# A change to a kernel

A Trainium2 kernel in raw Bass. Each change is traced through the code before it is run; then its result is given, and at the end why.

## The inputs

From the reference program:

~~~python
D_MODEL = 1024
BATCH = 1
SEQ = 256
DEPTH = 1
CHUNK = 64
SG_BLOCK = 128
A_WIDTH = 1024
A_GROUPS = 8
A_GROUP_DIM = A_WIDTH // A_GROUPS
B_WIDTH = 1024
B_GROUPS = 8
CONV_WIDTH = 3
D_FF = 4 * D_MODEL
N_BRANCHES = 2
EPS = 1e-6
IN_COLS = 2 * A_WIDTH + 3 * B_WIDTH + N_BRANCHES * D_MODEL
D_MIX = D_MODEL
D_MLSTM = D_MIX // 2
D_MOBA = D_MIX - D_MLSTM
MLSTM_HEADS = 4
MLSTM_HEAD_DIM = D_MLSTM // MLSTM_HEADS
MLSTM_CHUNK = 64
CONV_WIDTH_2 = 4
MOBA_HEADS = 8
MOBA_HEAD_DIM = D_MOBA // MOBA_HEADS
MOBA_BLOCK = 256
MOBA_TOPK = 3
MOBA_Q_CHUNK = 32
N_GROUPS = 4
EXPERTS_PER_GROUP = 8
N_EXPERTS = N_GROUPS * EXPERTS_PER_GROUP
EXPERT_TOPK = 2
D_EXPERT = 512
MOE_ROW_BLOCK = 256
IN_COLS_2 = 4 * D_MLSTM + 2 * MLSTM_HEADS + 3 * D_MOBA
_drawn_inputs = setup_inputs
def setup_inputs(seed=0):
    out = dict(first_inputs(seed))
    for name, value in second_inputs(seed + 1).items():
        if name != "x":
            out[name + "_2"] = value
    return out
def setup_inputs(seed=0):
    import zlib
    import numpy as np
    out = dict(_drawn_inputs(seed))
    spreads = {}
    factors = {'b_gate': 8.0,
     'b_ada_2': 2.906,
     'g_norm1_2': 8.0,
     'b_conv_2': 8.0,
     'g_mlstm_head_2': 8.0,
     'g_norm2_2': 5.031,
     'b_router_group_2': 8.0,
     'b_router_expert_2': 8.0,
     'g_final_2': 2.86}
    for name, (base, spread) in spreads.items():
        noise = np.random.default_rng([zlib.crc32(name.encode()), seed]).standard_normal(out[name].shape)
        drawn = base * np.exp(spread * noise) if base else spread * noise
        out[name] = __import__('jax').numpy.asarray(drawn.astype(out[name].dtype))
    for name, factor in factors.items():
        out[name] = (out[name] * factor).astype(out[name].dtype)
    return out
~~~

## The kernel

This version passes the check below. Parts that the changes do not touch are left out, as marked.

~~~python
import numpy as np
import concourse.bass as bass
from concourse import mybir
DT = mybir.dt
F32 = DT.float32
F32R = DT.float32r
I32 = DT.int32
U32 = DT.uint32
ACT = mybir.ActivationFunctionType
ALU = mybir.AluOpType
AX = mybir.AxisListType.X
EPS = 1e-6
D = 1024
BIG = 1.0e30
FAR = 4096.0
NE = 32
SLOTS = 64
NOV = 8
RAW = 6
RING = 3
LATE = 96
PIECED = (0, 1)
# ... lines 23 to 29 stand in the diff
for _n, _w in (("g_mix", 8), ("g_nf", 8), ("g2", 8), ("g_ff", 8), ("g1", 8), ("b_s", 8), ("conv", 24), ("conv2", 32),
# ... lines 31 to 33 left out
NVEC = _at
CST = {}
_at = 0
for _n, _w in WIDTHS:
    CST[_n] = _at
    _at += _w
NCST = _at
CW = dict(WIDTHS)
W_IN_ORDER = (2, 3, 0, 1, 6, 7, 8, 9, 4, 5, 10, 11, 12, 13)
QK, VM, OM, GT, QA, KA, VA = 0, 1024, 1536, 2048, 2056, 2568, 3080
TURNED = {"x": 0, "a": 4, "z": 8, "b": 12, "m": 16, "f": 20, "x2": 24, "mix": 28, "x3": 30}
SPLIT = {"h": 0, "a": 8, "c": 12, "m": 16, "f": 20, "n": 28, "mx": 44}
X_AT = {"1": 0, "2": 4, "3": 8, "4": 12}
ST_AT = {"1": 0, "2": 2}
# ... lines 48 to 54 stand in the diff
OUT = {"ml0": 1, "av0": 2, "av1": 3, "ml1": 4}
# ... lines 56 to 59 left out
        self.i, self.kind, self.src, self.chunks, self.info = i, kind, src, chunks, info
        self.nth = nth
        self.raw, self.before = raw, before
        self.loaded = before.loaded + 16 if before else 16 if i else 0
# ... lines 64 to 69 left out
class Kit:
    def __init__(self, nc, A, out):
# ... lines 72 to 113 stand in the diff
        self.x = slot("x", 0, [128, 2, 1024])
# ... lines 115 to 141 left out
        self.ch = slot("ch", 8, [128, 8, 256], F32R)
# ... lines 143 to 149 stand in the diff
        self.zh = [slot(f"zh{k}", 1, [128, 4, 256], F32R, 4096 * k) for k in range(2)]
# ... lines 151 to 174 left out
        self.mix = slot("mix", 10, [128, 2, 1024])
# ... lines 176 to 183 left out
        self.gx = slot("gx", 1, [128, 512], F32, 4608)
# ... lines 185 to 206 stand in the diff
    def V(self, n, k, rows=slice(0, 128)):
        return self.vec[rows, VEC[n] + k:VEC[n] + k + 1]
    def stat(self, k, n=1):
        return self.st[:, k:k + n]
    def ring(self, n):
        return n % RING if n < FIRST2 else RING if n == FIRST2 else (n - 1) % RING
# ... lines 213 to 216 left out
    def order_weights(self):
        A, self.halves, self.of, n_ada = self.A, [], {"mm": [], "ada": []}, [0]
        self.piece_of, self.in_raw = {}, {}
        def add(kind, src, chunks, info=None):
            i = len(self.halves)
            raw = i % RAW if i < LATE else i % (RAW // 2)
# ... lines 223 to 263 left out
        self.experts = []
        self.n_static = 0
        def expert(j, w, k, src):
            self.piece_of[j, w, k] = len(self.experts)
# ... lines 268 to 276 stand in the diff
                    one(j, "gu", k)
                if j > 0:
                    one(j - 1, "d", 0)
# ... lines 280 to 310 stand in the diff
        return (self.S[f"first{c // 2}"], 16) if h.i == 0 else (self.S[f"raw{h.raw}"], h.loaded)
    def hidden(self, j):
        return self.HL if j in (NE - 1, NE + NOV - 1) else self.HT
# ... lines 314 to 317 left out
    def parted(self, j):
        return j if j < NE else j - 1
# ... lines 320 to 335 stand in the diff
            misc[0] += 1
        def pair(name, n, sem, value):
            use(name, (2 * (n % 2), sem, value - 1), (2 * (n % 2) + 1, sem, value))
# ... lines 339 to 421 left out
        def block_uses(base, n):
# ... lines 423 to 425 left out
            for j in range(base, base + n + 1):
                p = j // 4 + 1
                gathers = j % 4 == 3 and 4 * p < base + n
                if j < base + n:
                    use(f"gu{j}", (j % 2, "GU", j + 1))
# ... lines 431 to 437 stand in the diff
                    use(f"gat{p}_{q}", ((j + 1) % 2, f"xt{q % 2}", 4 * p + q // 2 * 2 + 2))
# ... lines 439 to 443 left out
def pe_program(e, K):
    S, raw, whi, wlo, bank, C = K.S, K.raw, K.whi, K.wlo, K.bank, K.C
    def free(use):
        for sem, value in K.before[use]:
            e.wait_ge(sem, value)
    def turn(use, src, k):
# ... lines 450 to 459 left out
        elif n in PIECED or c == 0:
            e.wait_ge(S[side], n + 1)
    def dense_half(n, xh, xl, hf, banks, start, stop, ready=None, each=None):
# ... lines 463 to 482 left out
    def dense(use, n, xh, xl, ready=None, mid=None):
# ... lines 484 to 491 left out
        for hf in range(2):
# ... lines 493 to 508 left out
    def dense_turned(use, n, xh, xl, ready=None, mid=None, each=None):
        free(use)
        b = K.at[use]
        for hf in range(2):
# ... lines 513 to 536 left out
        for hf in range(2):
# ... lines 538 to 556 left out
    for _ in range(2):
# ... lines 558 to 620 left out
    def ff2_half(p, hf, n, ts, qs=(0, 1)):
# ... lines 622 to 684 left out
        for k, (row, sem, value) in enumerate((("i", "F", 2), ("w0", "E", 1))):
# ... lines 686 to 789 left out
    def last(t, g, chunks=range(4), h=None):
# ... lines 791 to 851 left out
# ... lines 852 to 864 stand in the diff
                e.wait_ge(S["tl"], 3)
            b = K.at[f"gat{p}_{q}"][0]
# ... lines 867 to 874 left out
        def turn_p(p):
# ... lines 876 to 888 stand in the diff
            if hf == 0:
                free(f"gu{j}")
            for q in (2 * hf, 2 * hf + 1):
# ... lines 892 to 901 left out
                m.then_inc(S["eused"], 1)
                if between:
                    between(q)
# ... lines 905 to 913 stand in the diff
                free(f"down{j}")
                e.wait_ge(S["hf"], j + 1)
            b, HT = K.at[f"down{j}"][0], K.hidden(j)
            for hf in halves:
                i = K.piece_of[j, "d", hf]
                for c in range(2):
                    if i == K.n_static - 1 and c == 0:
                        e.wait_ge(S["first0"], 32)
# ... lines 922 to 933 stand in the diff
            else:
# ... lines 935 to 941 stand in the diff
# ... lines 942 to 949 left out
        for j in range(base + 1, base + n - 1):
            gate_up(j, 0)
            p = j // 4 + 1
            gathers = j % 4 == 3 and 4 * p < base + n
# ... lines 954 to 978 left out
        down(j, (0, 1))
# ... lines 980 to 991 stand in the diff
        h = K.mm[n]
        e.wait_ge(S[f"raw{h.raw}"], h.loaded)
        if K.left(n):
            e.wait_ge(S["used"], K.left(n))
# ... lines 996 to 1002 left out
    def two(b):
        return b[:, :].rearrange("p (c t) -> p c t", c=2)
    def squares(src, k, junk, scale=1.0):
        e.activation(junk, src, ACT.Square, scale=scale, accum_out=stat(k)).then_inc(S["sq"], 1)
    def root(nth, k, w=2):
# ... lines 1008 to 1027 left out
    def leave(use, p, dst, o, fn, done, scaled=True):
# ... lines 1029 to 1350 left out
    def blocks(base, n):
        def turned_p(p):
            b = K.at[f"turn{p}"][0]
# ... lines 1354 to 1377 stand in the diff
                e.wait_ge(S["comb"], j)
            for q in range(2):
                r = slice(64 * q, 64 * q + 64)
                e.activation(K.Y[q][r, :], K.at[f"down{j}"][0][r, :], ACT.Copy).then_inc(S["yh"], 1)
# ... lines 1382 to 1399 left out
        count = None
# ... lines 1401 to 1420 left out
    count = blocks(0, NE)
# ... lines 1422 to 1441 left out
def dve_program(e, K):
    S, raw, whi, wlo, bank, C, V, stat = K.S, K.raw, K.whi, K.wlo, K.bank, K.C, K.V, K.stat
# ... lines 1444 to 1479 left out
    def inv_rms(nth, k, n, w=2):
# ... lines 1481 to 1645 left out
# ... lines 1646 to 1652 stand in the diff
        e.tensor_copy(K.gws[:, :, o], K.gw[:, :, i_]).then_inc(S["gw_s"], 1)
        e.wait_ge(S["gw_s"], 2 * k + 1)
        e.tensor_tensor(K.gws[:, :, l_], K.gw[:, :, i_], K.gws[:, :, o].bitcast(F32), ALU.subtract).then_inc(S["gw_s"], 1)
# ... lines 1656 to 1712 left out
        e.tensor_scalar(K.diag[:, t, :], C("ident"), stat(22 + t), None, ALU.mult).then_inc(S["diag"], 1)
# ... lines 1714 to 1810 left out
        e.tensor_tensor(d, d, C("pen_st").unsqueeze(1).broadcast_to([128, 4, 128]), ALU.add).then_inc(S["pen"], 1)
# ... lines 1812 to 1855 left out
    def heads(t):
        k, b = 40 + 16 * t, K.at[f"ml{t}"]
        e.wait_ge(S["out_mm"], OUT[f"ml{t}"])
        for n in range(2):
            if n:
                e.wait_ge(S["mden"], 4 * t + 2)
            for i in range(2):
                d, s_ = b[i][:, 0:258].rearrange("p (h d) -> p h d", h=2)[:, :, 128], stat(k + 2 * i, 2)
                if n:
                    ins = e.scalar_tensor_tensor(out=s_, in0=d, scalar=-1.0, in1=s_, op0=ALU.mult, op1=ALU.max)
                else:
                    ins = e.tensor_tensor(s_, d, K.ecol[:, t, 2 * i:2 * i + 2], ALU.max)
# ... lines 1868 to 1871 left out
        for i in range(2):
            e.tensor_tensor(K.mix[:, t, 256 * i:256 * i + 256].rearrange("p (h d) -> p h d", h=2),
                            b[i][:, 0:258].rearrange("p (h d) -> p h d", h=2)[:, :, 0:128],
                            stat(k + 2 * i, 2).unsqueeze(2).broadcast_to([128, 2, 128]), ALU.mult).then_inc(S["mnum"], 1)
    probs_turned(0)
    lo(86)
# ... lines 1878 to 1884 stand in the diff
    e.tensor_reduce(K.wrq[:, :], K.wrp[:, :, :].rearrange("p c n -> p n c"), AX, ALU.add).then_inc(S["router"], 1)
# ... lines 1886 to 1946 left out
    def normed_lo(t, o=slice(0, 1024)):
        e.wait_ge(S["rs"], 9 + t)
# ... lines 1949 to 1955 stand in the diff
# ... lines 1956 to 1961 left out
    for h in range(2):
        e.wait_ge(S["turned"], TURNED["x3"] + 4 + h)
        e.tensor_copy(K.h2T[:, 4 + 2 * h:6 + 2 * h, 128:256],
                      K.at["x3T11"][h][:, 256 * h:256 * h + 256].rearrange("p (c s) -> p c s",
# ... lines 1966 to 1972 stand in the diff
# ... lines 1973 to 1976 left out
    n_rt = [0]
    def step(ins):
        n_rt[0] += 1
        ins.then_inc(S["rt"], 1)
        e.wait_ge(S["rt"], n_rt[0])
    def wide(ap, n):
        return ap.broadcast_to([128, 2, n])
    def issue(ins):
        n_rt[0] += 1
        ins.then_inc(S["rt"], 1)
        return n_rt[0]
    G, E_, top, at = lg[:, :, 0:4], lg[:, :, 4:36], K.top, K.top_at
# ... lines 1989 to 1999 left out
        issue(e.scalar_tensor_tensor(out=T1[:, t, :].rearrange("p (g n) -> p g n", g=4),
                                     in0=rs[:, t, 4:8].unsqueeze(2).broadcast_to([128, 4, 8]), scalar=-BIG,
                                     in1=E_[:, t, :].rearrange("p (g n) -> p g n", g=4), op0=ALU.mult, op1=ALU.add))
# ... lines 2003 to 2032 left out
    cnt = K.cnt
    n_cn = [0]
    def counted(ins):
        n_cn[0] += 1
        ins.then_inc(S["cn"], 1)
        e.wait_ge(S["cn"], n_cn[0])
# ... lines 2039 to 2065 stand in the diff
                e.wait_ge(S["turnP"], 2 * p)
            for t in range(2):
                src = rank[:, t, 4 * p - base:4 * p - base + 4].unsqueeze(2).broadcast_to([128, 4, SLOTS])
                e.tensor_tensor(K.PP[:, t, :, :], io4, src, ALU.is_equal).then_inc(S["PP"], 1)
        def gathered(p, q):
# ... lines 2071 to 2073 left out
            for c in range(2):
# ... lines 2075 to 2078 left out
                                        K.ada_cols[:, 16 + k:17 + k], ALU.mult, ALU.add)
# ... lines 2080 to 2094 stand in the diff
            e.scalar_tensor_tensor(out=(K.YS if whole else b)[:, :], in0=b[:, :], scalar=K.wsl[:, j % 4:j % 4 + 1],
                                   in1=K.gate2q[:, :], op0=ALU.mult, op1=ALU.mult).then_inc(S["ys"], 1)
            for q in range(0 if whole else 2):
                r, other = slice(64 * q, 64 * q + 64), slice(64 - 64 * q, 128 - 64 * q)
                e.wait_ge(S["yh"], 2 * K.parted(j) + q + 1)
                e.tensor_tensor(K.Y[q][other, :], b[r, :], K.Y[q][r, :].bitcast(F32), ALU.subtract).then_inc(S["yl"], 1)
# ... lines 2101 to 2106 left out
            weigh(0)
# ... lines 2108 to 2159 stand in the diff
        e.tensor_tensor(K.fin[:, t, 512 * n:512 * n + 512], K.at[f"moe{2 * t + n}"][0][:, :],
                        K.gfb[:, 512 * n:512 * n + 512], ALU.mult).then_inc(S["fin"], 1)
# ... lines 2162 to 2182 left out
def pool_program(e, K):
    S, A = K.S, K.A
# ... lines 2185 to 2188 left out
        elif g in (8, 9):
            e.wait_ge(S["m"], 4)
        elif g in (6, 7):
# ... lines 2192 to 2223 left out
        ada_col(g)
# ... lines 2225 to 2231 stand in the diff
        e.wait_ge(S["ada_st"], 8 * g + 8)
        e.partition_all_reduce(out, K.acc(g)[:, :], 128, bass.bass_isa.ReduceOp.add).then_inc(S["ada_rows"], 1)
# ... lines 2234 to 2256 left out
def sp_program(e, K):
    S, A = K.S, K.A
    def load(h):
# ... lines 2260 to 2266 left out
        if o:
            if o.kind == "mm":
                e.wait_ge(S["lo"], o.nth + 1)
# ... lines 2270 to 2311 stand in the diff
def build_two_blocks(nc, A, out):
    K = Kit(nc, A, out)
# ... lines 2314 to 2319 left out
def constants():
# ... lines 2321 to 2327 stand in the diff
    c[:, CST["iota64"]:CST["iota64"] + 64] = np.arange(64)[None] - FAR
# ... lines 2329 to 2335 left out
def lay_out(inputs):
# ... lines 2337 to 2342 left out
    vecs = np.concatenate([by_part(i["norm_mix_g"]), by_part(i["norm_final_g"]), by_part(i["g_norm2_2"]), by_part(i["norm_ff_g"]), by_part(i["g_norm1_2"]),
                           i["b_s"][0].T, by_part(i["conv_w"]), by_part(i["w_conv_2"]), by_part(i["b_conv_2"]),
# ... lines 2345 to 2354 stand in the diff
    arrays["w_sT"] = np.ascontiguousarray(i["w_s"][0].transpose(2, 0, 1))
# ... lines 2356 to 2358 left out
    A = {k: nc.dram_tensor(f"in_{k}", a.shape, F32, kind="ExternalInput").ap() for k, a in arrays.items()}
    out = nc.dram_tensor("out_0", (1, 256, 1024), F32, kind="ExternalOutput").ap()
    return A, out
# ... lines 2362 to 2368 stand in the diff
    r = _run(nc, [{f"in_{k}": a for k, a in arrays.items()}], core_ids=[0])
    return r.results[0]["out_0"]
~~~

## The check

Each version is built for the chip and then run in the instruction-level simulator with its race detector on. The run must end, and the outputs must be finite and agree with the reference within bounds. A version can fail by a data race, a semaphore race, a deadlock, NaN or inf, wrong values, a read of memory that it has not written, or a refusal by the build. The simulator fills memory that was never written with NaN and refuses most reads of bytes that still belong to an earlier tile.

## Change 1, to the kernel above

~~~diff
--- before.py
+++ after.py
@@ -23,7 +23,15 @@
 FIRST2 = 72
 MSC = 128 ** -0.5
 ASC = 64 ** -0.5
-WIDTHS = (("ident", 128), ("ident2", 64), ("lt", 128), ("pen_ts", 128), ("pen_st", 128), ("iota64", 64),
+SCRATCH = 2048
+UNITS = ("new0", "new1", "raw3", "raw4", "raw5", 12, 3, 7, 4, 2, "wlo1", 5, 6, 8, 9, "raw0", "raw1", "raw2", 10, "whi0",
+         "wlo0", "whi1", 0, 1, 11, "whi2", "wlo2")
+EBUFS = ("new0", "new1", "raw3", "raw4", "raw5", 12, 3, 7, 4, 2, 9, "raw0", "raw1", "raw2", 10, "whi0", "wlo0", "whi1",
+         "wlo1", 5, 6, 8)
+EARLY = (36, 40)
+SINGLE = 6
+PAIRED = 44
+WIDTHS = (("ident", 128), ("lt", 128), ("pen_ts", 128), ("pen_st", 128), ("iota64", 64),
           ("iota32", 32), ("ones", 128))
 VEC = {}
 _at = 0
@@ -48,7 +56,7 @@
 COUNTED = 25
 ROUTER = {"sum": 2, "a2c": 3, "wrs": 4, "br": 5}
 ROUTE = {"rank": 1, "over": 2}
-RT = {"max": 1, "mask": 15, "rank": 16, "gap": 19, "weights": 26}
+RT = {"max": 1, "mask": 15, "rank": 16, "gap": 19, "TW": 29}
 CONV0 = {"1": 0, "2": 8}
 CONV = {"1": 0, "2": 16}
 MIX = {"s": 0, "m": 2}
@@ -72,42 +80,48 @@
         self.A, self.out, self.nc = A, out, nc
         self.S = Sems(nc)
         self.bank = [nc.alloc_psum_tensor(f"bank{i}", [128, 512], F32) for i in range(8)]
-        base = 16512
-        slots = base + (RAW + 2 * RING) * 8192
-        rest = [slots + 13 * 8192]
+        base = SCRATCH + 128
+        rest = [base + 8192 * len(UNITS)]
+        place = {u: base + 8192 * k for k, u in enumerate(UNITS)}
+        assert place[1] - place[0] == place[6] - place[5] == place[9] - place[8] == 8192
         def slot(name, k, shape, dt=F32, off=0):
             n = int(np.prod(shape[1:])) * 4
             assert off + n <= 8192, name
-            return nc.alloc_sbuf_tensor_at(name, shape, dt, offset=slots + 8192 * k + off)
+            return nc.alloc_sbuf_tensor_at(name, shape, dt, offset=place[k] + off)
         def small(name, shape, dt=F32):
             n = (int(np.prod(shape[1:])) * 4 + 31) // 32 * 32
             t = nc.alloc_sbuf_tensor_at(name, shape, dt, offset=rest[0])
             rest[0] += n
             assert rest[0] <= 229360, name
             return t
-        self.raw = [nc.alloc_sbuf_tensor_at(f"raw{i}", [128, 2048], F32, offset=base + 8192 * i) for i in range(RAW)]
-        self.whi = [nc.alloc_sbuf_tensor_at(f"whi{i}", [128, 2048], F32R, offset=base + 8192 * (RAW + i))
-                    for i in range(RING)]
-        self.wlo = [nc.alloc_sbuf_tensor_at(f"wlo{i}", [128, 2048], F32R, offset=base + 8192 * (RAW + RING + i))
-                    for i in range(RING)]
+        self.raw = [slot(f"raw{i}", f"raw{i}", [128, 2048]) for i in range(RAW)]
+        self.whi = [slot(f"whi{i}", f"whi{i}", [128, 2048], F32R) for i in range(RING)]
+        self.wlo = [slot(f"wlo{i}", f"wlo{i}", [128, 2048], F32R) for i in range(RING)]
         self.whi.append(slot("whi72", 12, [128, 2048], F32R))
-        self.wlo.append(nc.alloc_sbuf_tensor_at("wlo72", [128, 2048], F32R, offset=slots + 8192 * 8 + 4096))
+        self.wlo.append(nc.alloc_sbuf_tensor_at("wlo72", [128, 2048], F32R, offset=place[8] + 4096))
         self.cst = small("cst", [128, NCST])
+        pens, lts = (rest[0] - 4 * (NCST - CST[n]) for n in ("pen_ts", "lt"))
+        assert CST["pen_st"] == CST["pen_ts"] + 128
         self.vec = small("vec", [128, NVEC])
         self.st = small("st", [128, 128])
-        self.tab = small("tab", [128, 6, 2, 32])
-        self.ovf = small("ovf", [128, 32], I32)
+        self.tab = small("tab", [128, 2, 2, 32])
+        self.late_tab = nc.alloc_sbuf_tensor_at("late_tab", [128, 4, 2, 32], F32, offset=pens)
+        self.over_tab = nc.alloc_sbuf_tensor_at("over_tab", [128, 2, 2, 32], F32, offset=place[1] + 4096)
+        self.ovf = small("ovf", [128, 16], I32)
         self.sc = small("silu_c", [128, 8])
         self.ada_cols = small("ada_cols", [128, 32])
         self.a1 = small("a1", [128, 8])
         self.a2c = small("a2c", [128, 8])
-        self.acol = small("acol", [128, 2, 4])
-        self.ecol = small("ecol", [128, 2, 4])
+        lg_at = rest[0]
         self.lg = small("lg", [128, 2, 36])
+        self.acol = nc.alloc_sbuf_tensor_at("acol", [128, 2, 4], F32, offset=lg_at)
+        self.ecol = nc.alloc_sbuf_tensor_at("ecol", [128, 2, 4], F32, offset=lg_at + 32)
         self.rs = small("rs", [128, 2, 16])
         self.top = small("top", [128, 2, 8])
         self.top_at = small("top_at", [128, 2, 8], U32)
-        self.cnt = small("cnt", [128, 8, 32])
+        cnt_lo = nc.alloc_sbuf_tensor_at("cnt_lo", [128, 4, 32], F32, offset=lts)
+        cnt_hi = small("cnt_hi", [128, 4, 32])
+        self.cnt = [(cnt_lo if k < 4 else cnt_hi)[:, k % 4, :] for k in range(8)]
         self.wsl = small("wsl", [128, 4])
         self.ok = small("ok", [128, 2, NOV])
         self.ow = small("ow", [128, 2, NOV])
@@ -143,7 +157,7 @@
         self.cl = slot("cl", 4, [128, 8, 256], F32R)
         self.mh = slot("mh", 1, [128, 8, 256], F32R)
         self.ml = slot("ml", 2, [128, 8, 256], F32R)
-        self.f2 = nc.alloc_sbuf_tensor_at("f2", [128, 8, 2, 256], F32R, offset=slots + 5 * 8192)
+        self.f2 = nc.alloc_sbuf_tensor_at("f2", [128, 8, 2, 256], F32R, offset=place[5])
         self.fh, self.fl = self.f2[:, :, 0, :], self.f2[:, :, 1, :]
         self.vjunk = slot("vjunk", 4, [128, 1024])
         self.zz = [slot(f"zz{k}", 3, [128, 4, 256], F32, 4096 * k) for k in range(2)]
@@ -185,22 +199,23 @@
         self.junk4 = slot("junk4", 1, [128, 2, 512])
         self.wrs = slot("wrs", 11, [128, 8, 36], F32, 6144)
         self.h2T = slot("h2T", 8, [128, 8, 256])
-        self.th = nc.alloc_sbuf_tensor_at("th", [128, 2, 1024], F32R, offset=base + 8192 * (RAW + 2))
-        self.tl = nc.alloc_sbuf_tensor_at("tl", [128, 2, 1024], F32R, offset=base + 8192 * (RAW + RING + 2))
-        self.XT = nc.alloc_sbuf_tensor_at("XT", [128, 5, 8, SLOTS], F32, offset=slots)
-        self.GU = slot("GU", 1, [128, 512], F32, 2048)
-        self.SG = self.HT = slot("SG", 1, [128, 4, SLOTS], F32, 4096)
+        self.th = slot("th", "whi2", [128, 2, 1024], F32R)
+        self.tl = slot("tl", "wlo2", [128, 2, 1024], F32R)
+        self.XT = nc.alloc_sbuf_tensor_at("XT", [128, 5, 8, SLOTS], F32, offset=place[0])
+        self.YS = slot("YS", 1, [128, 512])
+        self.H = slot("H", 1, [128, 256], F32, 2048)
+        self.TW = slot("TW", 1, [128, 256], F32R, 3072)
+        self.HT = slot("HT", 1, [128, 2, 2, SLOTS], F32, 4096)
         self.Y = [slot("Y0", 11, [128, 512], F32R), slot("Y1", 11, [128, 512], F32R, 6144)]
-        self.YS = slot("YS", 1, [128, 512], F32, 2048)
         self.PP = slot("PP", 11, [128, 2, 4, SLOTS], F32R, 2048)
-        self.HL = slot("HL", 11, [128, 4, SLOTS], F32, 2048)
+        self.HL = slot("HL", 11, [128, 2, 2, SLOTS], F32, 2048)
         self.PT = [slot(f"PT{k}", 1, [128, 256], F32R, 5120 + 1024 * k) for k in range(3)]
-        self.PT.append(nc.alloc_sbuf_tensor_at("PT3", [128, 256], F32R, offset=slots + 13 * 8192 + 4 * CST["pen_ts"]))
-        self.gfb = nc.alloc_sbuf_tensor_at("gfb", [128, 1024], F32, offset=base + 8192 * (RAW + 2))
+        self.PT.append(nc.alloc_sbuf_tensor_at("PT3", [128, 256], F32R, offset=pens))
+        self.gfb = slot("gfb", "whi2", [128, 1024])
         self.sqx = slot("sqx", 3, [128, 2, 1024])
         self.fin = slot("fin", 0, [128, 2, 1024])
         self.order_weights()
-        self.expert_buffers(slot, base)
+        self.expert_buffers(slot, place)
         self.place_psum()
     def C(self, n, lo=0, hi=None, rows=slice(0, 128)):
         return self.cst[rows, CST[n] + lo:CST[n] + (CW[n] if hi is None else hi)]
@@ -268,9 +283,10 @@
             self.experts.append((src, j))
         part = {"gu": A["w_expert_gate_up_2"], "d": A["w_expert_down_2"]}
         def fixed(e, w, k):
-            expert(e, w, k, part[w][e, k])
+            expert(e, w, k, part[w][e, k // 2])
         def moving(j, w, k):
-            expert(NE + j, w, k, lambda v: part[w][bass.ds(v, 1), k].rearrange("a p n -> p (a n)"))
+            o = 2048 * (k % 2)
+            expert(NE + j, w, k, lambda v: part[w][bass.ds(v, 1), k // 2, :, o:o + 2048].rearrange("a p n -> p (a n)"))
         for base, n, one in ((0, NE, fixed), (NE, NOV, moving)):
             for j in range(n + 1):
                 for k in range(4 if j < n else 0):
@@ -280,31 +296,37 @@
                     one(j - 1, "d", 1)
             self.n_static = self.n_static or len(self.experts)
         self.mm = self.of["mm"]
-    def expert_buffers(self, slot, base):
+    def expert_buffers(self, slot, place):
         S, n_mm = self.S, len(self.mm)
-        self.ebuf = []
-        def buffer(tensor, sem, before, *freed):
-            self.ebuf.append((tensor, S[sem], before, freed))
-        for r in (*range(RAW // 2, RAW), None, *range(RAW // 2)):
-            if r is None:
-                buffer(slot("es12", 12, [128, 2048]), "es12", 0, ("used", FIRST2 + 1))
-                buffer(slot("es3", 3, [128, 2048]), "es3", 0, ("mix_mm", MIX["s"] + 2))
-                buffer(slot("es7", 7, [128, 2048]), "es7", 0, ("mix_mm", MIX["m"] + 4))
-                buffer(slot("es4", 4, [128, 2048]), "es4", 0, ("out_mm", OUT["av1"]))
-                for k in (9, 2):
-                    buffer(slot(f"es{k}", k, [128, 2048]), f"es{k}", 0, ("out_mm", OUT["ml1"]))
-            else:
-                h = self.in_raw[r]
-                buffer(self.raw[r], f"raw{r}", h.loaded, ("lo", h.nth + 1))
-        buffer(slot("es10", 10, [128, 2048]), "es10", 0, ("turned", TURNED["mix"] + 2))
+        self.ebuf, self.epair = [], []
+        freed = {12: ("used", FIRST2 + 1), 3: ("mix_mm", MIX["s"] + 2), 7: ("mix_mm", MIX["m"] + 4),
+                 4: ("out_mm", OUT["av1"]), 9: ("out_mm", OUT["ml1"]), 2: ("out_mm", OUT["ml1"]),
+                 10: ("turned", TURNED["mix"] + 2), 5: ("used", n_mm), 6: ("used", n_mm), 8: ("route_mm", 1)}
+        for r in range(RAW):
+            freed[f"raw{r}"] = ("lo", self.in_raw[r].nth + 1)
         for n in range(n_mm - RING + 1, n_mm):
-            for k, side in enumerate(("whi", "wlo")):
-                w = self.ring(n) + RING * k
-                t = self.nc.alloc_sbuf_tensor_at(f"e_{side}{self.ring(n)}", [128, 2048], F32, offset=base + 8192 * (RAW + w))
-                buffer(t, f"e_{side}{self.ring(n)}", 0, ("used", n + 1))
-        for k in (5, 6):
-            buffer(slot(f"es{k}", k, [128, 2048]), f"es{k}", 0, ("used", n_mm))
-        buffer(slot("es8", 8, [128, 2048]), "es8", 0, ("route_mm", 1))
+            for side in ("whi", "wlo"):
+                freed[f"{side}{self.ring(n)}"] = ("used", n + 1)
+        for k, u in enumerate(EBUFS):
+            if k % 2 == 0:
+                assert place[EBUFS[k + 1]] - place[u] == 8192
+                self.epair.append(self.nc.alloc_sbuf_tensor_at(f"ep{k // 2}", [128, 4096], F32, offset=place[u]))
+            raw = str(u).startswith("raw")
+            self.ebuf.append((self.epair[k // 2][:, 2048 * (k % 2):2048 * (k % 2) + 2048], S[u if raw else f"e_{u}"],
+                              self.in_raw[int(u[3:])].loaded if raw else 0, freed.get(u)))
+        self.order_transfers()
+    def order_transfers(self):
+        n, ns = len(self.ebuf), self.n_static
+        self.transfers, self.landing = [], []
+        at = [before for _, _, before, _ in self.ebuf]
+        i = 0
+        while i < len(self.experts):
+            two = PAIRED <= i < ns - SINGLE and i % 2 == 0
+            at[i % n] += 16
+            for _ in range(2 if two else 1):
+                self.landing.append((self.ebuf[i % n][1], at[i % n]))
+            self.transfers.append((i, 2 if two else 1))
+            i += 2 if two else 1
     def acc(self, g):
         return self.ada_acc[g - 4 if 6 <= g < 10 else g % 2]
     def landed(self, h, c):
@@ -320,16 +342,15 @@
     def weights(self, i):
         return self.ebuf[i % len(self.ebuf)][0]
     def loaded(self, i):
-        _, sem, before, _ = self.ebuf[i % len(self.ebuf)]
-        return sem, before + 16 * (i // len(self.ebuf) + 1)
+        return self.landing[i]
     def place_psum(self):
         S, self.at, self.before = self.S, {}, {}
         freed = [None] * 8
         def use(name, *places):
-            self.at[name] = [self.bank[b] for b, _, _ in places]
-            self.before[name] = [freed[b] for b, _, _ in places if freed[b] is not None]
-            for b, sem, value in places:
-                freed[b] = (S[sem], value)
+            self.at[name] = [self.bank[b] for b, *_ in places]
+            self.before[name] = [end for b, *_ in places for end in freed[b] or ()]
+            for b, sem, value, *more in places:
+                freed[b] = [(S[sem], value)] + [(S[s], v) for s, v in more]
         misc = [0]
         def other(name, sem, value):
             use(name, (4 + misc[0] % 4, sem, value))
@@ -431,7 +452,7 @@
                 if j == 2:
                     use("over", (2, "count", 1))
                 if j < base + n and j % 2 == 0:
-                    use(f"turn{j // 2}", (3, "pt", 4 * j + 8))
+                    use(f"turn{j // 2}", (3, "pt", 2 * j + 4, ("wsl", 2 * j + 4)))
                 if j > base:
                     use(f"hid{j - 1}", (2, "hf", j))
                 for q in range(4 if gathers else 0):
@@ -852,13 +873,13 @@
     keep_x(0, 1)
     keep_x(1, 0)
     keep_x(1, 1)
-    MK = K.tab[:, 1, :, :]
+    MK = K.late_tab[:, 0, :, :]
     free("rank")
     e.wait_ge(S["rt"], RT["mask"])
     b = K.at["rank"][0]
     e.matmul(b[:, 0:64], C("lt"), MK.rearrange("p t n -> p (t n)"), start=True, stop=False, skip_group_check=True)
     e.matmul(b[:, 32:64], C("ones"), MK[:, 0, :], start=False, stop=True, skip_group_check=True).then_inc(S["route_mm"], 1)
-    def blocks(base, n, weight):
+    def blocks(base, n):
         def gather(p, q):
             free(f"gat{p}_{q}")
             if p == 0 and q == 2:
@@ -876,13 +897,11 @@
             free(f"turn{p}")
             e.wait_ge(S["PP"], 2 * (p // 2) + 2)
             if p == 0:
-                e.wait_ge(S["rt"], RT["weights"])
+                e.wait_ge(S["rt"], RT["TW"])
             b, o = K.at[f"turn{p}"][0], 2 * (p % 2)
-            Pm = [K.PP[:, t, o:o + 2, :].rearrange("p x s -> p (x s)").bitcast(F32) for t in range(2)]
-            for t in range(2):
-                e.transpose(b[:, 128 * t:128 * t + 128], Pm[t], C("ident"))
-            for t in range(2):
-                m = e.matmul(b[:, 256:258], Pm[t], weight(t, 2 * p - base), start=t == 0, stop=t == 1)
+            for t in (1, 0):
+                m = e.matmul(b[:, 192 - 192 * t:384 - 192 * t], K.PP[:, t, o:o + 2, :].rearrange("p x s -> p (x s)"),
+                             K.TW[:, 64 * t:64 * t + 192], start=True, stop=True)
             m.then_inc(S["turnP"], 1)
         def gate_up(j, hf, between=None):
             b = K.at[f"gu{j}"][0]
@@ -905,9 +924,8 @@
         def middle(j):
             free(f"hid{j}")
             e.wait_ge(S["GU"], j + 1)
-            for f in range(4):
-                m = e.transpose(K.at[f"hid{j}"][0][:, 128 * f:128 * f + 128], K.GU[:, 128 * f:128 * f + 128],
-                                C("ident"))
+            for c in range(2):
+                m = e.transpose(K.at[f"hid{j}"][0][:, 128 * c:128 * c + 128], K.H[:, 128 * c:128 * c + 128], C("ident"))
             m.then_inc(S["hid_mm"], 1)
         def down(j, halves=(0, 1)):
             if 0 in halves:
@@ -922,12 +940,12 @@
                     elif c == (i == K.n_static - 1):
                         e.wait_ge(*K.loaded(i))
                     for q in range(2):
-                        m = e.matmul(b[64 * q:64 * q + 64, :], HT[:, 2 * hf + c, :],
+                        m = e.matmul(b[64 * q:64 * q + 64, :], HT[:, c, hf, :],
                                      K.weights(i)[:, 1024 * c + 512 * q:1024 * c + 512 * q + 512],
                                      start=hf == 0 and c == 0, stop=hf == 1 and c == 1)
                 m.then_inc(S["eused"], 1)
         def combine(j):
-            e.wait_ge(S["pt"], 4 * j + 2)
+            e.wait_ge(S["pt"], 2 * j + 2)
             whole = j == base + n - 1
             if whole:
                 e.wait_ge(S["ys"], j + 1)
@@ -935,7 +953,7 @@
                 e.wait_ge(S["yl"], 2 * K.parted(j) + 2)
             for t in range(2):
                 for q in range(2):
-                    o, pt = K.at[f"moe{2 * t + q}"][0][:, :], K.PT[j % 4][:, 128 * t:128 * t + 128]
+                    o, pt = K.at[f"moe{2 * t + q}"][0][:, :], K.PT[j % 4][:, 128 - 128 * t:256 - 128 * t]
                     if whole:
                         r = slice(64 * q, 64 * q + 64)
                         m = e.matmul(o, pt[r, :].bitcast(F32), K.YS[r, :], start=False, stop=True, skip_group_check=True)
@@ -980,12 +998,12 @@
         combine(j - 1)
         combine(j)
     e.wait_ge(S["tl"], 2)
-    blocks(0, NE, lambda t, j: K.tab[:, 0, t, j:j + 2])
+    blocks(0, NE)
     e.wait_ge(S["ovf"], 1)
     count = e.value_load(K.ovf[0:1, 0:1], min_val=0, max_val=NOV - 1)
     with e.If(count > 0):
-        e.wait_ge(S["cn"], COUNTED + 89)
-        blocks(NE, NOV, lambda t, j: K.ow[:, t, j:j + 2])
+        e.wait_ge(S["cn"], COUNTED + 91)
+        blocks(NE, NOV)
 def act_program(e, K):
     S, raw, whi, bank, V, stat = K.S, K.raw, K.whi, K.bank, K.V, K.stat
     def hi(n):
@@ -1354,24 +1372,22 @@
             e.wait_ge(S["turnP"], p + 1)
             if p > 1:
                 e.wait_ge(S["comb"], 2 * p - 2)
-                e.wait_ge(S["ys"], 2 * p - 2)
             for i in range(2):
                 k, own = (2 * p + i) % 4, slice(64 * i, 64 * i + 64)
+                P = b[own, 0:384].rearrange("p (k n) -> p k n", k=3)[:, 0:3:2, :]
                 for r in (slice(0, 64), slice(64, 128)):
-                    e.activation(K.PT[k][r, :], b[own, 0:256], ACT.Copy).then_inc(S["pt"], 1)
-                for r in (slice(0, 64), slice(64, 128)):
-                    e.activation(K.wsl[r, k:k + 1], b[own, 256 + i:257 + i], ACT.Copy).then_inc(S["pt"], 1)
+                    e.activation(K.PT[k][r, :].rearrange("p (t n) -> p t n", t=2), P, ACT.Copy).then_inc(S["pt"], 1)
         def gate_up(j):
             e.wait_ge(S["eused"], K.piece_of[j, "gu", 3] + 1)
             if j:
                 e.wait_ge(S["hid_mm"], j)
-            e.activation(K.GU[:, :], K.at[f"gu{j}"][0][:, :], ACT.Copy).then_inc(S["GU"], 1)
+            e.activation(K.H[:, :], K.at[f"gu{j}"][0][:, 0:256], ACT.Silu).then_inc(S["silu"], 1)
         def middle(j):
             e.wait_ge(S["hid_mm"], j + 1)
-            if j:
-                e.wait_ge(S["hf"], j)
-            e.activation(K.SG[:, :, :] if K.hidden(j) is K.HT else K.hidden(j)[:, :, :], K.at[f"hid{j}"][0][:, :].rearrange("p (f g s) -> p f g s", f=4, g=2)[:, :, 0, :],
-                         ACT.Silu).then_inc(S["silu"], 1)
+            if j and K.hidden(j) is K.HT:
+                e.wait_ge(S["eused"], K.piece_of[j - 1, "d", 1] + 1)
+            e.activation(K.hidden(j)[:, :, :, :].rearrange("p c w s -> p (c w s)"), K.at[f"hid{j}"][0][:, 0:256],
+                         ACT.Copy).then_inc(S["hf"], 1)
         def down(j):
             e.wait_ge(S["ys"], j + 1)
             if j:
@@ -1646,7 +1662,7 @@
     inv_rms(3, 16, D)
     e.wait_ge(S["rs"], 3)
     e.tensor_tensor(stat(16, 2), stat(16, 2), stat(16, 2), ALU.mult).then_inc(S["st"], 1)
-    e.wait_ge(S["l_gw"], 16)
+    e.wait_ge(S["l_late"], 16)
     e.wait_ge(S["gw_z"], 1)
     for k in range(2):
         o, l_, i_ = slice(32 * k, 32 * k + 4), slice(64 + 32 * k, 68 + 32 * k), slice(4 * k, 4 * k + 4)
@@ -1878,7 +1894,7 @@
     probs_turned(1)
     heads(0)
     e.wait_ge(S["l_col"], 256)
-    e.wait_ge(S["l_late"], 80)
+    e.wait_ge(S["l_late"], 96)
     e.tensor_tensor(K.wrp[:, :, :], K.wr[:, :, :], K.ada_cols[:, 16:24].unsqueeze(2).broadcast_to([128, 8, 36]),
                     ALU.mult).then_inc(S["router"], 1)
     e.wait_ge(S["router"], ROUTER["sum"] - 1)
@@ -1949,7 +1965,7 @@
         e.wait_ge(S["th"], t + 1)
         e.scalar_tensor_tensor(out=K.tl[:, t, o], in0=K.x[:, t, o], scalar=stat(4 * t), in1=K.th[:, t, o].bitcast(F32),
                                op0=ALU.mult, op1=ALU.subtract).then_inc(S["tl"], 1)
-    e.memset(K.tab[:, 3, :, 0:1], -3.0e38).then_inc(S["router"], 1)
+    e.memset(K.late_tab[:, 1, :, 0:1], -3.0e38).then_inc(S["router"], 1)
     x3_out(0, 0)
     x3_out(0, 1)
     x3_rms(0)
@@ -1966,7 +1982,8 @@
                                                                            c=2)).then_inc(S["h2T_d"], 1)
     x3_root(1)
     lg, rs = K.lg, K.rs
-    WT, MK, RK, T0, T1, T2 = (K.tab[:, k, :, :] for k in range(6))
+    WT, RK = (K.tab[:, k, :, :] for k in range(2))
+    MK, T0, T1, T2 = (K.late_tab[:, k, :, :] for k in range(4))
     e.wait_ge(S["route_mm"], 1)
     e.wait_ge(S["router"], ROUTER["br"])
     e.wait_ge(S["rs"], 10)
@@ -2039,27 +2056,29 @@
     def count_overflow(j):
         if j == 2:
             e.wait_ge(S["route_mm"], ROUTE["over"] + 1)
-            e.tensor_copy(cnt[:, 0, :], K.at["over"][0][:, 0:32]).then_inc(S["count"], 1)
+            e.tensor_copy(cnt[0], K.at["over"][0][:, 0:32]).then_inc(S["count"], 1)
             e.wait_ge(S["count"], 1)
         elif j < 6:
-            counted(e.tensor_scalar(cnt[:, j - 2, :], cnt[:, 0, :], float(SLOTS * (j - 2)), None, ALU.is_gt))
+            counted(e.tensor_scalar(cnt[j - 2], cnt[0], float(SLOTS * (j - 2)), None, ALU.is_gt))
         elif j == 6:
-            counted(e.tensor_tensor(cnt[:, 1, :], cnt[:, 1, :], cnt[:, 2, :], ALU.add))
-            counted(e.tensor_tensor(cnt[:, 1, :], cnt[:, 1, :], cnt[:, 3, :], ALU.add))
+            counted(e.tensor_tensor(cnt[1], cnt[1], cnt[2], ALU.add))
+            counted(e.tensor_tensor(cnt[1], cnt[1], cnt[3], ALU.add))
         elif j == 7:
-            counted(e.memset(cnt[:, 2, :], 0.0))
-            counted(e.tensor_tensor_scan(cnt[:, 3, :], cnt[:, 1, :], cnt[:, 2, :], 0.0, ALU.add, ALU.add))
+            counted(e.memset(cnt[2], 0.0))
+            counted(e.tensor_tensor_scan(cnt[3], cnt[1], cnt[2], 0.0, ALU.add, ALU.add))
         elif j == 8:
-            counted(e.tensor_tensor(cnt[:, 4, :], cnt[:, 3, :], cnt[:, 1, :], ALU.subtract))
-            e.tensor_copy(K.ovf[:, 0:1], cnt[:, 3, 31:32]).then_inc(S["ovf"], 1)
+            counted(e.tensor_tensor(cnt[4], cnt[3], cnt[1], ALU.subtract))
+            e.tensor_copy(K.ovf[:, 0:1], cnt[3][:, 31:32]).then_inc(S["ovf"], 1)
         elif j < 9 + NOV:
             i = j - 9
-            counted(e.tensor_scalar(cnt[:, 5, :], cnt[:, 3, :], float(i), None, ALU.is_le))
-            counted(e.tensor_reduce(cnt[:, 6, i:i + 1], cnt[:, 5, :], AX, ALU.add))
+            counted(e.tensor_scalar(cnt[5], cnt[3], float(i), None, ALU.is_le))
+            counted(e.tensor_reduce(cnt[6][:, i:i + 1], cnt[5], AX, ALU.add))
         elif j == 9 + NOV:
-            counted(e.tensor_scalar(cnt[:, 7, 0:NOV], cnt[:, 6, 0:NOV], float(NE - 1), None, ALU.min))
-            e.tensor_copy(K.ovf[:, 8:8 + NOV], cnt[:, 7, 0:NOV]).then_inc(S["ovf"], 1)
+            counted(e.tensor_scalar(cnt[7][:, 0:NOV], cnt[6][:, 0:NOV], float(NE - 1), None, ALU.min))
+            e.tensor_copy(K.ovf[:, 8:8 + NOV], cnt[7][:, 0:NOV]).then_inc(S["ovf"], 1)
     io4 = C("iota64").unsqueeze(1).broadcast_to([128, 4, SLOTS])
+    def weight_parts(n):
+        return [K.TW[:, :].rearrange("p (k n) -> p k n", k=4)[:, 0:4:3, o:o + n] for o in (0, 32)]
     def blocks(base, n, rank):
         def one_hots(p, rank=rank):
             if p > 0:
@@ -2080,15 +2099,17 @@
                 m.then_inc(S["xt0"], 1)
         def middle(j):
             e.wait_ge(S["silu"], j + 1)
-            last = K.hidden(j) is not K.HT
-            if j and not last:
-                e.wait_ge(S["eused"], K.piece_of[j - 1, "d", 1] + 1)
-            e.tensor_tensor(K.hidden(j)[:, :, :], (K.hidden(j) if last else K.SG)[:, :, :],
-                            K.at[f"hid{j}"][0][:, :].rearrange("p (f g s) -> p f g s", f=4, g=2)[:, :, 1, :],
-                            ALU.mult).then_inc(S["hf"], 1)
+            e.tensor_tensor(K.H[:, :], K.H[:, :], K.at[f"gu{j}"][0][:, 256:512], ALU.mult).then_inc(S["GU"], 1)
+        def slot_weights(p):
+            e.wait_ge(S["turnP"], p + 1)
+            for i in range(2):
+                k, own, c = (2 * p + i) % 4, slice(64 * i, 64 * i + 64), 2 * p + i - base
+                parts = K.at[f"turn{p}"][0][own, 128:256].rearrange("p (k n) -> p k n", k=4)[:, :, c]
+                for r in (slice(0, 64), slice(64, 128)):
+                    e.tensor_reduce(K.wsl[r, k:k + 1], parts, AX, ALU.add).then_inc(S["wsl"], 1)
         def down(j):
             e.wait_ge(S["eused"], K.piece_of[j, "d", 1] + 1)
-            e.wait_ge(S["pt"], 4 * j + 4)
+            e.wait_ge(S["wsl"], 2 * j + 2)
             if j > base:
                 e.wait_ge(S["yl"], 2 * K.parted(j))
             b, whole = K.at[f"down{j}"][0], j == base + n - 1
@@ -2108,52 +2129,65 @@
         gathered(base // 4, 2)
         if base == 0:
             weigh(1)
+            hi, lo = weight_parts(NE)
+            step(e.tensor_copy(hi, WT))
+            step(e.tensor_tensor(lo, WT, hi.bitcast(F32), ALU.subtract))
+            issue(e.tensor_copy(K.TW[:, 64:192], C("ident")))
+            assert n_rt[0] == RT["TW"]
         count = None
-        for j in range(base, base + n + 1):
+        for j in range(base, base + n):
             if j == NE - 4:
                 e.wait_ge(S["ovf"], 2)
                 count = e.value_load(K.ovf[0:1, 0:1], min_val=0, max_val=NOV - 1)
-            if j == base + n:
-                middle(j - 1)
             if base + 1 < j:
                 down(j - 2)
             if 2 <= j < NE:
                 count_overflow(j)
-            gathers = j % 4 == 3 and 4 * (j // 4 + 1) < base + n
-            if gathers:
+            if j % 2 == 0 and j > base:
+                slot_weights(j // 2)
+            if j % 4 == 3 and 4 * (j // 4 + 1) < base + n:
                 gathered(j // 4 + 1, 0)
-            if base < j < base + n:
-                middle(j - 1)
-            if gathers:
                 gathered(j // 4 + 1, 2)
             if j % 4 == 2 and 4 * (j // 4 + 1) < base + n:
                 one_hots(j // 4 + 1)
-        return count, lambda: down(base + n - 1)
-    count, last_down = blocks(0, NE, RK)
+            if j < base + n - 1:
+                middle(j)
+            if j == base:
+                slot_weights(base // 2)
+        def finish():
+            middle(base + n - 1)
+            down(base + n - 2)
+            down(base + n - 1)
+        return count, finish
+    count, finish = blocks(0, NE, RK)
     with e.If(count > 0):
-        last_down()
+        finish()
         assert n_cn[0] == COUNTED
         ok, ow = K.ok, K.ow
-        kb = cnt[:, 4, :].unsqueeze(1).broadcast_to([128, 2, 32])
-        hot = cnt[:, 5, :].unsqueeze(1).broadcast_to([128, 2, 32])
+        T0, T1 = (K.over_tab[:, k, :, :] for k in range(2))
+        kb = cnt[4].unsqueeze(1).broadcast_to([128, 2, 32])
+        hot = cnt[5].unsqueeze(1).broadcast_to([128, 2, 32])
         counted(e.scalar_tensor_tensor(out=T0, in0=kb, scalar=float(SLOTS), in1=RK, op0=ALU.mult, op1=ALU.add))
         for j in range(NOV):
-            counted(e.tensor_scalar(cnt[:, 5, :], cnt[:, 4, :], float(j), None, ALU.is_le))
-            counted(e.tensor_scalar(cnt[:, 6, :], cnt[:, 3, :], float(j), None, ALU.is_gt))
-            counted(e.tensor_tensor(cnt[:, 5, :], cnt[:, 5, :], cnt[:, 6, :], ALU.mult))
+            counted(e.tensor_scalar(cnt[5], cnt[4], float(j), None, ALU.is_le))
+            counted(e.tensor_scalar(cnt[6], cnt[3], float(j), None, ALU.is_gt))
+            counted(e.tensor_tensor(cnt[5], cnt[5], cnt[6], ALU.mult))
             counted(e.tensor_tensor(T1, T0, hot, ALU.mult))
             counted(e.tensor_reduce(ok[:, :, j:j + 1], T1, AX, ALU.add))
             counted(e.tensor_scalar(ok[:, :, j:j + 1], ok[:, :, j:j + 1], float(-SLOTS * (j + 1)), None, ALU.add))
-            counted(e.tensor_reduce(cnt[:, 7, 16:17], cnt[:, 5, :], AX, ALU.add))
-            counted(e.tensor_scalar(cnt[:, 7, 17:18], cnt[:, 7, 16:17], -FAR, FAR, ALU.mult, ALU.add))
-            counted(e.tensor_scalar(ok[:, :, j:j + 1], ok[:, :, j:j + 1], cnt[:, 7, 17:18], None, ALU.add))
+            counted(e.tensor_reduce(cnt[7][:, 16:17], cnt[5], AX, ALU.add))
+            counted(e.tensor_scalar(cnt[7][:, 17:18], cnt[7][:, 16:17], -FAR, FAR, ALU.mult, ALU.add))
+            counted(e.tensor_scalar(ok[:, :, j:j + 1], ok[:, :, j:j + 1], cnt[7][:, 17:18], None, ALU.add))
             counted(e.tensor_tensor(T1, WT, hot, ALU.mult))
             counted(e.tensor_reduce(ow[:, :, j:j + 1], T1, AX, ALU.add))
+        hi, lo = weight_parts(NOV)
+        counted(e.tensor_copy(hi, ow[:, :, :]))
+        counted(e.tensor_tensor(lo, ow[:, :, :], hi.bitcast(F32), ALU.subtract))
         blocks(NE, NOV, ok)[1]()
         e.wait_ge(S["comb"], NE + NOV)
-    last_down()
+    finish()
     e.wait_ge(S["comb_t0"], NE)
-    e.wait_ge(S["l_gfb"], 16)
+    e.wait_ge(S["l_cst"], 32)
     def gained(t, n):
         if n == 0:
             e.wait_ge(S["sq"], 30 + 2 * t)
@@ -2225,7 +2259,7 @@
     ada_start(6)
     e.wait_ge(S["m"], 4)
     e.dma_start(K.gw[:, :, :],
-                A["w_in_2"][0][:, GT:GT + 8].rearrange("(c p) n -> p c n", p=128)).then_inc(S["l_gw"], 16)
+                A["w_in_2"][0][:, GT:GT + 8].rearrange("(c p) n -> p c n", p=128)).then_inc(S["l_late"], 16)
     e.wait_ge(S["used"], 36)
     e.memset(K.gws[:, :, :].bitcast(F32), 0.0).then_inc(S["gw_z"], 1)
     def ada_row(g, out):
@@ -2270,42 +2304,47 @@
             else:
                 e.wait_ge(S["ada_st"], 4 * o.nth + 4)
         e.dma_start(K.raw[h.raw][:, :].rearrange("p (c n) -> p c n", c=h.chunks), h.src).then_inc(S[f"raw{h.raw}"], 16)
-    def load_expert(i, src):
+    def load_expert(i, count, src):
         n = len(K.ebuf)
         if i >= n:
-            e.wait_ge(S["eused"], i - n + 1)
-        else:
-            for name, value in K.ebuf[i][3]:
-                e.wait_ge(S[name], value)
+            e.wait_ge(S["eused"], i + count - n)
+        elif K.ebuf[i][3]:
+            name, value = K.ebuf[i][3]
+            e.wait_ge(S[name], value)
         sem, _ = K.loaded(i)
-        if i == K.n_static - 1:
+        if count == 2:
+            e.dma_start(K.epair[i % n // 2][:, :], src).then_inc(sem, 16)
+        elif i == K.n_static - 1:
             e.dma_start(K.weights(i)[:, 0:1024], src[:, 0:1024]).then_inc(S["first0"], 16)
             e.dma_start(K.weights(i)[:, 1024:2048], src[:, 1024:2048]).then_inc(sem, 16)
-            return
-        e.dma_start(K.weights(i)[:, :], src).then_inc(sem, 16)
+        else:
+            e.dma_start(K.weights(i), src).then_inc(sem, 16)
+    def load_fixed(i, count):
+        o = 2048 * (i % 2)
+        load_expert(i, count, K.experts[i][0][:, o:o + 2048 * count])
     e.dma_start(K.cst[:, 0:CW["ident"]], A["cst"][:, 0:CW["ident"]]).then_inc(S["l_x0"], 16)
     e.dma_start(K.x[:, 0, :], A["x"][0, 0:128, :]).then_inc(S["l_x0"], 16)
     e.dma_start(K.x[:, 1, :], A["x"][0, 128:256, :]).then_inc(S["l_x1"], 16)
-    e.dma_start(K.vec[:, :], A["vecs"]).then_inc(S["l_vec"], 16)
-    early = {LATE + 2 + k + k // 3: k for k in range(4)}
-    early[len(K.halves) - 4] = 4
-    early[len(K.halves) - 2] = 5
+    e.dma_start(K.vec[:, 0:NVEC], A["vecs"]).then_inc(S["l_vec"], 16)
+    first = EARLY + tuple(LATE + 2 + k + k // 3 for k in range(4)) + (len(K.halves) - 4, len(K.halves) - 2)
+    early = {h: k for k, h in enumerate(first)}
     for h in K.halves:
         load(h)
         if h.i in early:
-            load_expert(early[h.i], K.experts[early[h.i]][0])
-    for i in range(len(early), K.n_static):
-        load_expert(i, K.experts[i][0])
+            load_fixed(early[h.i], 1)
+    for i, count in K.transfers:
+        if len(early) <= i < K.n_static:
+            load_fixed(i, count)
     e.wait_ge(S["ovf"], 2)
     count = e.value_load(K.ovf[0:1, 0:1], min_val=0, max_val=NOV - 1)
     with e.If(count > 0):
         for i in range(K.n_static, len(K.experts)):
             block = K.experts[i][1] - NE
             v = e.value_load(K.ovf[0:1, 8 + block:9 + block], min_val=0, max_val=NE - 1)
-            load_expert(i, K.experts[i][0](v))
+            load_expert(i, 1, K.experts[i][0](v))
         e.wait_ge(S["gat"], NE + NOV)
     e.wait_ge(S["gat"], NE)
-    e.dma_start(K.gfb[:, :], A["g_final_2"].broadcast_to([128, 1024])).then_inc(S["l_gfb"], 16)
+    e.dma_start(K.gfb[:, :], A["g_final_2"].broadcast_to([128, 1024])).then_inc(S["l_cst"], 16)
     e.wait_ge(S["out0"], 2)
     e.dma_start(K.out[0, 0:128, :], K.fin[:, 0, :]).then_inc(S["s_out"], 16)
     e.wait_ge(S["s_out"], 32)
@@ -2321,7 +2360,6 @@
     c = np.zeros((128, NCST), np.float32)
     i = np.arange(128)
     c[:, CST["ident"]:CST["ident"] + 128] = np.eye(128)
-    c[:, CST["ident2"]:CST["ident2"] + 64] = (i[:, None] % 64 == np.arange(64)[None])
     c[:, CST["lt"]:CST["lt"] + 128] = (i[:, None] < i[None]) - FAR * np.eye(128)
     c[:, CST["pen_ts"]:CST["pen_ts"] + 128] = np.where(i[None] > i[:, None], -BIG, 0.0)
     c[:, CST["pen_st"]:CST["pen_st"] + 128] = np.where(i[:, None] > i[None], BIG, 0.0)
@@ -2345,10 +2383,10 @@
                            by_part(i["c_2"]), bg], axis=1)
     arrays = {k: np.ascontiguousarray(i[k]) for k in _NAMES}
     gate_up = np.stack([i["w_expert_gate_2"][0], i["w_expert_up_2"][0]], axis=1)
-    gate_up = gate_up.reshape(NE, 2, 4, 2, 128, 512).transpose(0, 2, 4, 1, 3, 5)
-    arrays["w_expert_gate_up_2"] = np.ascontiguousarray(gate_up.reshape(NE, 4, 128, 2048))
-    down = i["w_expert_down_2"][0].reshape(NE, 2, 2, 128, 1024).transpose(0, 1, 3, 2, 4)
-    arrays["w_expert_down_2"] = np.ascontiguousarray(down.reshape(NE, 2, 128, 2048))
+    gate_up = gate_up.reshape(NE, 2, 2, 2, 2, 128, 2, 256).transpose(0, 2, 5, 3, 6, 4, 1, 7)
+    arrays["w_expert_gate_up_2"] = np.ascontiguousarray(gate_up.reshape(NE, 2, 128, 4096))
+    down = i["w_expert_down_2"][0].reshape(NE, 1, 4, 128, 1024).transpose(0, 1, 3, 2, 4)
+    arrays["w_expert_down_2"] = np.ascontiguousarray(down.reshape(NE, 1, 128, 4096))
     arrays["norm_final_g"] = arrays["norm_final_g"].reshape(1, -1)
     arrays["g_final_2"] = arrays["g_final_2"].reshape(1, -1)
     arrays["vecs"] = np.ascontiguousarray(vecs)
@@ -2362,7 +2400,7 @@
 def kernel(**inputs):
     import concourse.bacc as _bacc
     from concourse.bass_utils import run_bass_kernel_spmd as _run
-    nc = _bacc.Bacc("TRN2", target_bir_lowering=False, num_devices=1)
+    nc = _bacc.Bacc("TRN2", target_bir_lowering=False, num_devices=1, dynamic_dma_scratch_size=SCRATCH)
     arrays = lay_out(inputs)
     A, out = make(nc, arrays)
     build_two_blocks(nc, A, out)
~~~

### Trace

1. Hunks in order.
- Constants: `SCRATCH = 2048`, `UNITS` (27 slots of 8192 B), `EBUFS` (22), `ident2` dropped, `RT["TW"]: 29`.
- Kit: all places rebuilt; `tab` cut to 2 planes; `late_tab` and `PT3` on the pen constants; `over_tab` in unit 1; `acol`/`ecol` inside `lg`; half of `cnt` on `lt`; new `H`, `TW`; `GU`, `SG` gone; `YS` at unit 1 offset 0.
- Transfers: pieces fetched in pairs from 44 to 185; `landing` list.
- PSUM: `turn` freed by `pt` and `wsl`.
- PE: `turn_p` becomes two float32r matmuls; `middle` makes two transposes.
- ACT: `Silu` from `gu` into `H`, copy of `hid` into `HT`.
- DVE: gate product, `slot_weights`, `TW` built, new loop order, `finish`.
- Pool/SP: `l_gw` becomes `l_late`, `l_gfb` becomes `l_cst`.
- Host: gate/up and down relaid.

2. Space. Base 2176 + 27·8192 = 223360; limit 229360, so 6000 B. cst is 736 columns, 2944 B. st 512, tab 512, ovf 64, sc 32, ada_cols 128, a1 32, a2c 32, lg 288, rs 128, top 64, top_at 64, cnt_hi 512, wsl 32, ok 64, ow 64. Total with cst 5472, leaving 528 B for `vec`. The printed widths reach 104; the rest are left out. 128 columns would fit with 16 B spare. Unresolved, but no overrun is shown.

3. Adjacency. `UNITS` puts 0,1 at 22,23; 5,6 at 11,12; 8,9 at 13,14. The `EBUFS` pairs sit at (0,1), (2,3), (4,5), (6,7), (8,9), (14,15), (16,17), (18,19), (20,21), (10,11), (12,13). Every assert holds, and `f2`, `wlo72` and `XT` keep two consecutive units.

4. Does piece parity match the half fetched? Each j adds four `gu` pieces, then two `d` pieces, so i%2 equals k%2. A pair at even i is `gu` 0,1 or 2,3, or `d` 0,1, one source row of 4096. Parity holds.

5. Transfer counts. Piece 0 takes new0 with no condition; nothing else lives there. Piece 44 (two) waits `eused` ≥ 44+2-22 = 24, so pieces 22 and 23 are finished. Both landing entries are the even buffer's semaphore. Piece 186 is single, and the odd buffer's counter was not raised by pairs, matching the DMAs issued. Piece 191 keeps `first0` for the first half. Early loads: pieces 2 to 4 go to raw3 to raw5, 5 to unit 12, 6 and 7 to units 3 and 7, at the halves used before. Values agree.

6. Layout. Gate/up piece order is h, c, gate/up, 256. The old piece was (gate/up, c, 512), so the unseen PE slices now give row half h and columns gate 256 | up 256. `H` row 64h+s column n is feature 256h+n. The transpose of block c gives feature 256h+128c+p at `HT[:, c, h, :]`. Down half hf, chunk c holds rows (2hf+c)·128, equal to 256hf+128c. The values match.

7. `turn_p`. t=1 writes columns 0:192 from `TW[:, 64:256]` (P1 transposed, then parts 1). t=0 writes 192:384 from `TW[:, 0:192]` (parts 0, then P0 transposed). The second `start=True` clears bits, but nothing accumulates. Columns 128:256 are hi1, lo1, hi0, lo0, each 32 wide, so `[:, :, c]` sums four parts. `P` takes blocks 0 and 2, so PT is t=1 then t=0, and `combine` reads 128-128t. Correct. `TW` is full after hi, lo and ident; rt goes 26, 27, 28, 29.

8. Unit 1 bytes: YS 0:2048, H 2048:3072, TW 3072:4096, HT 4096:5120, PT 5120:8192. XT is 10240 B, so its fifth part covers YS. YS is written only after `eused` of the last down, hence after every gate_up matmul. The overflow gather follows `combine` on PE, and matmuls complete in program order. Closed.

9. H handoff. ACT writes H after `hid_mm` ≥ j, DVE multiplies after `silu` ≥ j+1, PE transposes after `GU` ≥ j+1. The gu bank is freed by the same `GU`, after both readers. HT rewrite waits `eused` of the previous down; HL is written once per block, after PE has passed the turns reading PP. Closed.

10. wsl and pt values. p adds 4 to each. j=0 needs wsl 2; j=31 needs 64, and p=15 ends at 64. PT reuse waits `comb` 2p-2; wsl reuse at j=2p follows down(2p-3), whose `yl` down(2p-2) waits for.

11. Deadlock trial. At j=2, DVE runs down(0), the count, slot_weights(1) (turnP 2), one_hots(1), middle(2). PE's down(0), ahead of turn(1), needs pt 4 and wsl 4; slot_weights(0) ran at the end of j=0. At j=3 the gather bank needs `GU` 3, from middle(2) at the end of DVE's j=2, before gathered(1,0). PE's exact order is partly left out; no cycle shows. At the end, `finish` does middle(31) before down(30), so PE can proceed.

12. late_tab under PT3. ACT writes PT3 after turnP 2. Rank reads of MK precede it, and the routing steps precede rt 29. The `over` matmul line is left out; the bank plan puts it before turn1. over_tab covers HT only after `finish` waited for the last `eused`; PE enters overflow at cn+91, and 1+88+2 = 91. Running `finish` again after an overflow comes after all `comb`, so its writes reach nothing still read.

13. Bank 3: ACT's copies and DVE's `tensor_reduce` both wait `turnP` ≥ p+1, and neither waits for the other. Both are reads, in one bank and quadrant. The Trainium skill's PSUM page says reads against reads also collide on silicon, so this is a real chip hazard. Between the accesses no value depends on the order, since both are reads, and the next writer waits for both `pt` and `wsl`. Whether the check reports two readers is not shown.

14. Merged semaphores. `l_late` ≥ 16 now stands for gw. If another l_late DMA were in flight, the wait could be met by it; the other five issues are left out. `l_cst` ≥ 32 is the total after a load made very late. The smaller DMA scratch serves Pool DMAs; the gw load is 1024 short runs, about 65 per engine.

15. Weighing. No certain fault appears in the printed lines; arithmetic, layout and counts agree. The riskiest new access is DVE's read of the turn bank beside ACT's; its overwrite is closed by `("wsl", 2 * j + 4)` beside `pt`, though the read pair stays unordered. Next come the l_late merge and the space margin. The forecast is a pass, with a bank conflict the likeliest alternative.

Verdict before the run: it passes the check (chance of passing: 66 in 100).

### Result

The version failed with a data race.

~~~text
PsumBankConflict: PSUM bank conflict (core 0): DVE READ(bank3) and the earlier Activation READ(bank3) both use PSUM bank 3, partitions 0-31, and nothing orders them: the earlier instruction is Activation instruction #337 and engine DVE is only synchronized with Activation instructions through #335.
Prior Instruction I-2211 : ACT Activation out=[dt.float32r@PT0_179_set+16384:[[256, 64], [1, 256]]] in=[dt.float32@bank3_set:[[512, 64], [256, 2], [1, 128]], 0, 1, 0] func=ActivationFunctionType.Copy  update:S[pt]++1
Current Instruction I-4159 : DVE TensorReduce wait:S[turnP]>=1 out=[dt.float32@wsl_82_set:[[4, 64], [1, 1]]] in=[dt.float32@bank3_set+128:[[512, 64], [32, 4]]] op=AluOpType.add axis=AxisListType.X  update:S[wsl]++1
~~~

## Trying a fix

Step 13 found this fault. Activation #337 is the second `pt` copy of p=0 from bank3, I-4159 is `slot_weights(0)`'s first reduce, and DVE is synchronized only through #335. The repair must hold each p's reduces until its four copies end, at `pt` 4p+4.

~~~diff
--- before.py
+++ after.py
@@ -2103,4 +2103,5 @@
         def slot_weights(p):
             e.wait_ge(S["turnP"], p + 1)
+            e.wait_ge(S["pt"], 4 * p + 4)
             for i in range(2):
                 k, own, c = (2 * p + i) % 4, slice(64 * i, 64 * i + 64), 2 * p + i - base
~~~

The reduces now follow all four copies, and the bank's next writer already waits for both `pt` and `wsl`. The new risk is a deadlock: `turned_p(p)` must come before ACT needs DVE's `middle(2p)`. #335 is likely the Silu of `gate_up(0)`, directly before the copies, which fits. `comb` 2p-2 needs only earlier calls, `down` calls among them. The loop order is partly left out, and a later fault may have been hidden, so a pass is likely but not sure. Chance of passing: 77 in 100.

The patched version passed the check.

The run confirms that the conflict is gone and that no deadlock shows in the check; the patched version was not run on a chip. The `pt` wait cures the fault. It gives up the overlap of the Activation copies with the DVE reduces of the same turn, and the `turnP` wait before it is now implied. The try's "must" is too strong: each `i` reads its own 64 partitions of the bank, so a wait for `pt` at 4p+2i+2 before the reduces of each `i` would also keep the two engines out of one quadrant. The forecast's deadlock argument rested partly on left-out loops. No other printed place needs the same mend.

## Why change 1 failed

The rule that decides the case is in the Trainium skill's PSUM page: two engines may not be in one bank and 32-partition quadrant at once, reads against reads included. Before the change, the Activation engine made both the `K.PT` copies and the `K.wsl` copies, so the turn bank had one reader.

A chip would be harmed if the reads overlap (not run for this kernel): that page reports Activation-read with Vector-read raising `PSUM_COLLISION`, mostly with wrong data.

The trace in hindsight. Step 13 found the exact pair and called it a real chip hazard, then discounted it. It said "no value depends on the order, since both are reads" and "Whether the check reports two readers is not shown". The first is false: the PSUM page it cited says colliding readers mostly get wrong data. The second was true of the printed check, which lists a data race but does not mention a bank conflict; the result shows that a bank conflict between two readers counts as one.

The printed code sufficed. Step 15 said rightly that `("wsl", 2 * j + 4)` closes only the overwrite and that the read pair stays unordered, yet it found no certain fault and forecast a pass.

The space sum of step 2 (5472 B, 528 B left), the parity of steps 4 and 5 and the counts of step 10 recount correctly. The `l_late` merge of step 14 was no reported fault, and the patched version keeps it.

To carry over. When a change moves one of several reads of a PSUM bank to another engine, check that the two readers are ordered wherever they share a quadrant, not only that both finish before the next write. Two reads by different engines in one bank and quadrant, with nothing that orders them, are a conflict.
